# An adaptive-norm transformer block with two attention branches and gated convolutional feed-forward

A Trainium2 kernel in Tile, and a series of changes to it. Each change is traced through the code, then its result is given.

The kernel first normalises and modulates `x` and projects the first branch's queries, keys and values under `tc.manual_schedule()`. After that a `Stream` loads weights, splits them into high and low F32R parts and issues the remaining projection matmuls; each `stream.mm` step, or each half of one in `mm_fm`, raises `stream.events` by one and calls `tick()`, so tick n is the call made at event n. On these ticks generators such as `moba_pair`, `stick_pair`, `modulation` and the `put` functions issue their work between the matmuls. PSUM is divided into three `mm` banks for projections, four `sm` banks for scores and transposes and one `pp` bank for attention outputs. Tiles that share a tag pass a slot on in the order of their first writes, and data dependencies follow the order in which the code issues the instructions.

## The inputs

The reference program's inputs, by name, type and shape:

~~~text
x: float32 [1, 256, 1024]
c: float32 [1, 1024]
w_ada: float32 [1, 1024, 6144]
b_ada: float32 [1, 6144]
g_mix: float32 [1, 1024]
w_in: float32 [1, 1024, 5120]
w_br_moba: float32 [1, 512, 1024]
w_br_sb: float32 [1, 512, 1024]
w_out: float32 [1, 1024, 1024]
rel_bias: float32 [8, 32]
g_ffn: float32 [1, 1024]
w_up: float32 [1, 1024, 5632]
w_conv: float32 [1, 3, 5632]
b_conv: float32 [1, 5632]
w_down: float32 [1, 2816, 1024]
g_final: float32 [1024]
~~~

## The kernel

This version passes the check below.

~~~python
import math
from contextlib import ExitStack
import concourse.bass as bass
import concourse.tile as tile
from concourse import mybir
from concourse.masks import make_identity
from concourse._compat import with_exitstack
F32 = mybir.dt.float32
F32R = mybir.dt.float32r
AF = mybir.ActivationFunctionType
ALU = mybir.AluOpType
AX = mybir.AxisListType
PSUM = bass.MemoryType.PSUM
DRAM = bass.MemoryType.DRAM
P = 128
D = 1024
KT = D // P
S = 256
NT = S // P
HD = 64
NH = 8
HW = NH * HD
NHP = NH // 2
DFF = 2816
NF = DFF // P
BUCKETS = 32
MAXD = 128
EPS = 1e-6
NEG = -1e30
def bucket_ranges():
    half = BUCKETS // 2
    def bucket(n):
        if n < half:
            return n
        v = half + int(math.log(n / half) / math.log(MAXD / half) * (BUCKETS - half) + 1e-9)
        return min(v, BUCKETS - 1)
    out = {}
    for n in range(S):
        b = bucket(n)
        lo, hi = out.get(b, (n, n))
        out[b] = (min(lo, n), max(hi, n))
    return out
@with_exitstack
def block_kernel(ctx: ExitStack, tc: tile.TileContext, x, c, w_ada, b_ada, g_mix, w_in, w_br_moba,
                 w_br_sb, w_out, rel_bias, g_ffn, w_up, w_conv, b_conv, w_down, g_final, out):
    nc = tc.nc
    x = x[0]
    out = out[0]
    w_ada, w_in, w_up, w_down, w_out = w_ada[0], w_in[0], w_up[0], w_down[0], w_out[0]
    w_br_moba, w_br_sb, w_conv = w_br_moba[0], w_br_sb[0], w_conv[0]
    start = ExitStack()
    start.enter_context(tc.manual_schedule())
    const = ctx.enter_context(tc.tile_pool(name="const", bufs=1))
    rawp = ctx.enter_context(tc.tile_pool(name="rawp", bufs=3))
    whp = ctx.enter_context(tc.tile_pool(name="whp", bufs=6))
    wlp = ctx.enter_context(tc.tile_pool(name="wlp", bufs=6))
    adap = ctx.enter_context(tc.tile_pool(name="adap", bufs=2))
    small = ctx.enter_context(tc.tile_pool(name="small", bufs=2))
    mm = ctx.enter_context(tc.tile_pool(name="mm", bufs=3, space=PSUM))
    pp = ctx.enter_context(tc.tile_pool(name="pp", bufs=1, space=PSUM))
    sm = ctx.enter_context(tc.tile_pool(name="sm", bufs=4, space=PSUM))
    dram = ctx.enter_context(tc.tile_pool(name="dram", bufs=1, space=DRAM))
    att_scope = ExitStack()
    att = att_scope.enter_context(tc.tile_pool(name="att", bufs=1))
    aw = att_scope.enter_context(tc.tile_pool(name="aw", bufs=1))
    def bank(pool, name):
        return pool.tile([P, 512], F32, tag="bank", name=name)
    def slot(tag, shape, dtype, name):
        return const.tile(shape, dtype, tag=tag, name=name)
    cr = const.tile([KT, P], F32, name="cr")
    nc.sync.dma_start(cr, c.rearrange("o (r p) -> (o r) p", p=P))
    xs = []
    for t in range(NT):
        xt = slot(f"x{t}", [P, D], F32, f"x{t}")
        nc.scalar.dma_start(xt, x[t * P:(t + 1) * P, :])
        xs.append(xt)
    nc.scalar.preload_act_table_set("natural_log_exp_and_others")
    ones = const.tile([P, P], F32, name="ones")
    nc.vector.memset(ones, 1.0)
    neghalf = const.tile([P, 1], F32, name="neghalf")
    nc.vector.memset(neghalf, -0.5)
    ident = const.tile([P, P], F32, name="ident")
    nc.gpsimd.affine_select(ident, ones, pattern=[[1, P]], base=0, channel_multiplier=-1,
                            compare_op=ALU.is_equal, fill=0.0)
    ca = const.tile([P, KT], F32, name="ca")
    ce = const.tile([P, KT], F32, name="ce")
    cps = bank(sm, "cps")
    nc.tensor.transpose(cps[:, :KT], cr, ident[:KT, :KT])
    nc.scalar.activation(ce, cps[:, :KT], AF.Exp, scale=-1.0)
    nc.vector.tensor_scalar(ce, ce, 1.0, None, op0=ALU.add)
    nc.vector.reciprocal(ce, ce)
    nc.vector.tensor_mul(ca, ce, cps[:, :KT])
    warm = bank(sm, "warm")
    def warm_up(n):
        for _ in range(n):
            nc.tensor.matmul(warm[:, 0:P], ones, ident, start=True, stop=True)
    warm_up(24)
    def rstd_of(ss, name):
        ms = small.tile([P, 1], F32, tag="ms", name=f"ms_{name}")
        if ss.shape[1] == 2:
            nc.vector.tensor_add(ms, ss[:, 0:1], ss[:, 1:2])
            nc.vector.tensor_scalar(ms, ms, 1.0 / D, EPS, op0=ALU.mult, op1=ALU.add)
        else:
            nc.vector.tensor_scalar(ms, ss, 1.0 / D, EPS, op0=ALU.mult, op1=ALU.add)
        r = small.tile([P, 1], F32, tag="rstd", name=f"rstd_{name}")
        nc.gpsimd.tensor_tensor(r, ms, neghalf, op=ALU.pow)
        return r
    def raw_tile(name):
        return rawp.tile([P, 2048], F32, tag="raw", name=f"raw_{name}")
    def split(t, a, n, name, lo=None):
        wh = whp.tile([P, 1024], F32R, tag="wh", name=f"wh_{name}")
        wl = wlp.tile([P, 1024], F32R, tag="wl", name=f"wl_{name}")
        nc.scalar.copy(wh[:, :n], t[:, a:a + n])
        (lo or nc.vector).tensor_sub(wl[:, :n], t[:, a:a + n], wh[:, :n].bitcast(F32))
        return wh, wl
    def hilo(hi, lo, src_, scale=None):
        if scale is None:
            nc.scalar.copy(hi, src_)
            nc.vector.tensor_sub(lo, src_, hi.bitcast(F32))
        else:
            nc.scalar.activation(hi, src_, AF.Copy, scale=scale)
            nc.vector.scalar_tensor_tensor(lo, src_, scale, hi.bitcast(F32), op0=ALU.mult,
                                           op1=ALU.subtract)
    def tiles(*ts):
        def at(k):
            for t in ts:
                if k < t.shape[1]:
                    return t[:, k, :]
                k -= t.shape[1]
        return at
    def mm3(ps, xh, xl, k, t, wh, wl, c0, first, last):
        sl = slice(t * P, (t + 1) * P)
        n = ps.shape[-1]
        for i, (sx, w) in enumerate(((xh, wh), (xh, wl), (xl, wh))):
            nc.tensor.matmul(ps, sx(k)[:, sl], w[:, c0:c0 + n], start=first and i == 0, stop=last and i == 2)
    LOOK, PAIRS, RAWS = 2, 6, 3
    class Stage:
        def __init__(self, nm, kts, loader, xh, xl, finish, fm=False):
            self.nm, self.kts, self.loader = nm, kts, loader
            self.xh, self.xl, self.finish = xh, xl, finish
            self.fm = fm
            self.ps = [None] * NT
    class Stream:
        def __init__(self):
            self.units, self.raws = [], []
            self.banks, self.four = 0, False
            self.loaded = self.split_ = 0
            self.left, self.w = {}, {}
            self.events = 0
            self.on_pool = ()
        def add(self, st):
            first = len(self.units)
            for k0 in range(0, st.kts, 4):
                n = min(4, st.kts - k0)
                self.raws.append((st, k0, n, len(self.units)))
                for kk in range(0, n, 2):
                    self.left[len(self.units)] = NT
                    self.units.append((st, k0 + kk, len(self.raws) - 1, kk))
            return range(first, len(self.units))
        def ahead(self, u):
            while self.loaded < len(self.raws) and self.loaded < RAWS + self.raw_done():
                st, k0, n, _ = self.raws[self.loaded]
                t = raw_tile(f"{st.nm}_{k0}")
                st.loader(t[:, :n * 512].rearrange("p (k f) -> p k f", f=512), k0, n)
                self.w[("raw", self.loaded)] = t
                self.loaded += 1
            oldest = min((v for v, l in self.left.items() if l), default=len(self.units))
            if self.split_ < len(self.units) and self.split_ <= u + LOOK and self.split_ < oldest + PAIRS \
                    and self.units[self.split_][2] < self.loaded:
                st, k0, ri, kk = self.units[self.split_]
                self.w[self.split_] = split(self.w[("raw", ri)], kk * 512, 1024, f"{st.nm}_{k0}",
                                            nc.gpsimd if self.split_ in self.on_pool else None)
                self.split_ += 1
                return True
            return False
        def raw_done(self):
            return self.units[self.split_][2] if self.split_ < len(self.units) else len(self.raws)
        def bank(self, name):
            self.banks += self.four
            return bank(pp if self.four and self.banks % 4 == 0 else mm, name)
        def mm(self, t, u):
            st, k0, _, _ = self.units[u]
            while self.ahead(u):
                pass
            w = self.w[u]
            if t is None:
                return self.mm_fm(u, w)
            if k0 == 0:
                st.ps[t] = self.bank(f"ps_{st.nm}_{t}")
            for kk in range(2):
                mm3(st.ps[t], st.xh, st.xl, k0 + kk, t, w[0], w[1], kk * 512, k0 + kk == 0, k0 + kk == st.kts - 1)
            self.left[u] -= 1
            if k0 + 2 == st.kts:
                tasks.append([0, st.finish(t, st.ps[t])])
            self.events += 1
            tick()
        def mm_fm(self, u, w):
            st, k0, _, _ = self.units[u]
            first, last = k0 == 0, k0 + 2 == st.kts
            prods = [(kk, sx, wi) for kk in range(2) for sx, wi in ((st.xh, w[0]), (st.xh, w[1]), (st.xl, w[0]))]
            if first:
                st.ps = [None, None]
            def product(n, f):
                kk, sx, wi = prods[n]
                nc.tensor.matmul(st.ps[f // 2][:, f % 2 * S:(f % 2 + 1) * S],
                                 wi[:, kk * 512 + f * P:kk * 512 + (f + 1) * P], sx(k0 + kk),
                                 start=first and n == 0 and f % 2 == 0, stop=last and n == 5 and f % 2 == 1)
            for half in range(2):
                if first:
                    st.ps[half] = self.bank(f"ps_{st.nm}_{half}")
                if first or last:
                    for n in range(6):
                        for f in (2 * half, 2 * half + 1):
                            product(n, f)
                else:
                    for n in range(3 * half, 3 * half + 3):
                        for f in range(4):
                            product(n, f)
                self.left[u] -= 1
                if last:
                    tasks.append([0, st.finish(None, (half, st.ps[half]))])
                self.events += 1
                tick()
    pin = tc.keep_in_program_order
    tasks = []
    def tick():
        for task in list(tasks):
            task[0] -= 1
            if task[0] < 0:
                try:
                    task[0] = (next(task[1]) or 1) - 1
                except StopIteration:
                    tasks.remove(task)
    def drain():
        while tasks:
            tick()
    def spawn(gen, delay=0):
        tasks.append([delay, gen])
    stream = Stream()
    def together(us):
        for u in us:
            for t in (None,) if stream.units[u][0].fm else range(NT):
                stream.mm(t, u)
    def staggered(us, lag):
        us = list(us)
        for i in range(len(us) + lag):
            if i >= lag:
                stream.mm(1, us[i - lag])
            if i < len(us):
                stream.mm(0, us[i])
    def columns(wv, c0):
        def loader(dst, k0, n):
            nc.sync.dma_start(dst, wv[k0 * P:(k0 + n) * P, c0:c0 + 512].rearrange("(k p) f -> p k f", p=P))
        return loader
    def norm1(t):
        sq = slot(f"xn{t}", [P, D], F32, f"sq{t}")
        ss = small.tile([P, 1], F32, tag="ss1", name=f"ss1_{t}")
        nc.scalar.activation(sq, xs[t], AF.Square, accum_out=ss)
        r = rstd_of(ss, f"n1_{t}")
        nc.vector.tensor_scalar(xs[t][:, :S], xs[t][:, :S], r, None, op0=ALU.mult)
        return r
    hh = slot("hh", [P, KT, S], F32R, "hh")
    hl = slot("hl", [P, KT, S], F32R, "hl")
    rrow = slot("row2", [NH, 512], F32, "rrow")
    rdram = dram.tile([NH, 512], F32, name="rdram")
    trif = slot("trif", [P, P], F32, "trif")
    def bias_rows():
        nc.gpsimd.memset(rrow, NEG)
        for b, (n0, n1) in bucket_ranges().items():
            n = n1 - n0 + 1
            nc.gpsimd.tensor_copy(rrow[:, 255 - n1:256 - n0], rb[:, b:b + 1].to_broadcast([NH, n]))
        nc.gpsimd.dma_start(rdram, rrow)
        nc.gpsimd.affine_select(trif, ones, pattern=[[-1, P]], base=0, channel_multiplier=1,
                                compare_op=ALU.is_ge, fill=0.0)
    def bias_load():
        nc.gpsimd.dma_start(toep, bass.AP(tensor=rdram.tensor, offset=rdram.offset,
                                          ap=[[1, P], [512, NH], [1, S]]))
        yield 1
    onesr = const.tile([P, P], F32R, name="onesr")
    tri = const.tile([P, P], F32R, name="tri")
    toep = att.tile([P, NH, S], F32, tag="gb", name="toep")
    QA, KA, VA, QB, KB, VB, GA, GB = 0, 512, 1024, 1536, 2048, 2560, 3072, 4096
    M = [8, 0, 0, 0, 0, 0, 0, 0]
    KV, KV0 = [4, 4, 5, 6, 7, 7, 7, 7], [5, 4]
    psqk = [bank(mm if i else pp, f"pA{i}") for i in range(4)]
    psv = [bank(sm, f"pV{t}") for t in range(NT)]
    def ada_slot(j):
        if j % 3 == 2:
            return att.tile([P, 2048], F32, tag="gc", name=f"ada{j}")
        return slot(("h2h", "h2l")[j % 3], [P, 2048], F32, f"ada{j}")
    def ada_load(j):
        raw = ada_slot(j)
        for i in range(2):
            nc.sync.dma_start(raw[:, i * D:(i + 1) * D].rearrange("p (k f) -> p k f", f=P),
                              w_ada[:, i * D + j * P:i * D + (j + 1) * P].rearrange("(k p) f -> p k f", p=P))
        return raw.rearrange("p (i k f) -> p i k f", i=2, f=P)
    def win_load(j):
        raw = raw_tile(f"wA{j}")
        nc.sync.dma_start(raw[:, :1536], w_in[j * P:(j + 1) * P, QA:QA + 1536])
        return raw
    def kv(j, i):
        return KV0[i] if j == 0 else KV[j]
    def ada_mac(j, wk, acc=None, parts=slice(0, 2)):
        if acc is None:
            acc = small.tile([P, 2, P], F32, tag="acc0", name=f"acc0_{j}")
        a = acc[:, parts, :]
        for k in range(kv(j, parts.start)):
            if k == 0:
                nc.vector.tensor_scalar(a, wk[:, parts, 0, :], ca[:, 0:1], None, op0=ALU.mult)
            else:
                nc.vector.scalar_tensor_tensor(a, wk[:, parts, k, :], ca[:, k:k + 1], a, op0=ALU.mult, op1=ALU.add)
        return acc
    def transposes(j, ps, ts=range(NT)):
        for t in ts:
            nc.tensor.transpose(ps[:, t * P:(t + 1) * P], xs[t][:, j * P:(j + 1) * P], ident)
    def sums(j, ps, wk):
        for i in range(2):
            for k in range(kv(j, i), KT):
                nc.tensor.matmul(ps[:, S + i:S + i + 1], wk[:, i, k, :], ca[:, k:k + 1],
                                 start=i == 0 and k == kv(j, 0), stop=False)
    def acc_sums(j, ps, acc, parts=(0, 1)):
        for i in parts:
            nc.tensor.matmul(ps[:, S + i:S + i + 1], acc[:, i, :], ones[:, 0:1], start=False, stop=i == 1)
    def products(j, wp):
        def qk(n, f):
            nc.tensor.matmul(psqk[f // 2][:, f % 2 * S:(f % 2 + 1) * S], wp[0][n == 2][:, f * P:(f + 1) * P],
                             (hh, hl, hh)[n][:, j, :], start=j == 0 and n == 0 and f % 2 == 0,
                             stop=j == KT - 1 and n == 2 and f % 2 == 1)
        def v(n, t):
            nc.tensor.matmul(psv[t], (hh, hl, hh)[n][:, j, t * P:(t + 1) * P], wp[1][n == 2][:, 0:512],
                             start=j == 0 and n == 0, stop=j == KT - 1 and n == 2)
        if j == KT - 1:
            for b in (0, 2, 1, 3):
                for n in range(3):
                    for f in (2 * b, 2 * b + 1):
                        qk(n, f)
                        yield
            for t in range(NT):
                for n in range(3):
                    v(n, t)
                    yield
            return
        for n in range(3):
            for f in range(KT):
                qk(n, f)
                yield
            for t in range(NT):
                v(n, t)
                yield
    def run(gen, n=None):
        while n is None or n > 0:
            if next(gen, gen) is gen:
                return
            n = None if n is None else n - 1
    def modulated(j, ps):
        ab = small.tile([P, 2], F32, tag="ab", name=f"ab_{j}")
        nc.vector.tensor_scalar(ab[:, 0:1], ps[:, S + 1:S + 2], b1[:, 8 + j:9 + j], gmix[:, j:j + 1],
                                op0=ALU.add, op1=ALU.mult)
        nc.vector.tensor_scalar(ab[:, 1:2], ps[:, S:S + 1], vc[:, j:j + 1], None, op0=ALU.add)
        hf = small.tile([P, 512], F32, tag="hf", name=f"hf_{j}", bufs=3)[:, :S]
        nc.scalar.activation(hf, ps[:, :S], AF.Identity, bias=ab[:, 1:2], scale=ab[:, 0:1])
        nc.scalar.copy(hh[:, j, :], hf)
        return hf
    wks = {0: ada_load(0)}
    vr = const.tile([108, P], F32, name="vr")
    for a, e, v in ((0, 48, b_ada), (48, 56, g_mix), (56, 64, g_ffn), (64, 108, b_conv)):
        nc.sync.dma_start(vr[a:e], v.rearrange("o (r p) -> (o r) p", p=P))
    rb = const.tile([NH, BUCKETS], F32, name="rb")
    nc.sync.dma_start(rb, rel_bias)
    wws = {0: win_load(0)}
    for j in (1, 2):
        wks[j] = ada_load(j)
    wws[1] = win_load(1)
    r1 = [norm1(0)]
    acc0 = ada_mac(0, wks[0], parts=slice(0, 1))
    r1.append(norm1(1))
    ada_mac(0, wks[0], acc0, slice(1, 2))
    vps = bank(sm, "vps")
    nc.tensor.transpose(vps[:, :108], vr, ident[:108, :108])
    vc = const.tile([P, 108], F32, name="vc")
    nc.scalar.copy(vc, vps[:, :108])
    b1 = const.tile([P, 48], F32, name="b1")
    nc.vector.tensor_scalar(b1, vc[:, 0:48], 1.0, None, op0=ALU.add)
    gmix, gffn, bconv = vc[:, 48:56], vc[:, 56:64], vc[:, 64:108]
    bias_rows()
    spawn(bias_load(), 6)
    def w_hi(j):
        wh = whp.tile([P, 1024], F32R, tag="wh", name=f"whA{j}"), whp.tile([P, 1024], F32R, tag="wh", name=f"whB{j}")
        for i, a, n in ((0, 0, 512), (0, 512, 512), (1, 0, 512)) if j == 0 else ((0, 0, 1024), (1, 0, 512)):
            nc.scalar.copy(wh[i][:, a:a + n], wws[j][:, i * 1024 + a:i * 1024 + a + n])
            yield wh
    def w_lo(j, wh):
        wl = wlp.tile([P, 1024], F32R, tag="wl", name=f"wlA{j}"), wlp.tile([P, 1024], F32R, tag="wl", name=f"wlB{j}")
        def piece(eng, i, a, n):
            eng.tensor_sub(wl[i][:, a:a + n], wws[j][:, i * 1024 + a:i * 1024 + a + n], wh[i][:, a:a + n].bitcast(F32))
        piece(nc.gpsimd, 1, 0, 512)
        return [(wh[i], wl[i]) for i in range(2)], [lambda: piece(nc.vector, 0, 0, 1024)]
    def h_lo(j, hf):
        (nc.gpsimd if j > 1 else nc.vector).tensor_sub(hl[:, j, :], hf, hh[:, j, :].bitcast(F32))
    def load_on(j):
        if j + 3 < KT:
            wks[j + 3] = ada_load(j + 3)
        if j + 2 < KT:
            wws[j + 2] = win_load(j + 2)
    ps = bank(sm, "h1_0")
    transposes(0, ps)
    sums(0, ps, wks[0])
    acc_sums(0, ps, acc0, (0,))
    acc_sums(0, ps, acc0, (1,))
    warm_up(8)
    wh = w_hi(0)
    next(wh)
    hf = modulated(0, ps)
    wh = list(wh)[-1]
    for j in range(KT):
        if j + 1 < KT:
            acc = ada_mac(j + 1, wks[j + 1])
        h_lo(j, hf)
        wp, fill = w_lo(j, wh)
        if j == 0:
            fill += [lambda t=t: nc.vector.tensor_scalar(xs[t][:, S:], xs[t][:, S:], r1[t], None, op0=ALU.mult)
                     for t in range(NT)]
        for f in fill:
            f()
        todo = products(j, wp)
        if j + 1 < KT:
            run(todo, M[j])
            ps = bank(sm, f"h1_{j + 1}")
            transposes(j + 1, ps)
            sums(j + 1, ps, wks[j + 1])
            acc_sums(j + 1, ps, acc)
            wh = list(w_hi(j + 1))[-1]
            hf = modulated(j + 1, ps)
        run(todo)
        load_on(j)
        if j == 3:
            nc.scalar.copy(onesr, ones)
            nc.scalar.copy(tri, trif)
        tick()
    start.close()
    drain()
    def tokens(tp, n, back):
        tp = tp[:, 0:n * P].rearrange("p (a b) -> p a b", a=n)
        return tp[:, :, ::-1] if back else tp
    class QK:
        def __init__(self):
            self.q, self.k = {}, {}
        def place(self, tile_, at, what, pairs, ps, back=False):
            for i, hp in enumerate(pairs):
                getattr(self, what)[hp] = tile_[:, at + i, :], tile_[:, KT // 2 + at + i, :]
            n = len(pairs)
            hilo(*(tile_[:, m:m + n, :].rearrange("p a (b c) -> p (a b) c", c=P) for m in (at, KT // 2 + at)),
                 tokens(ps, 2 * n, back), 0.125 if what == "q" else None)
            yield 1
    def v_operand(nm):
        vh = att.tile([P, NT, HW], F32R, tag="vh", name=f"{nm}h")
        vl = att.tile([P, NT, HW], F32R, tag="vl", name=f"{nm}l")
        def put(t, ps):
            hilo(vh[:, t, :], vl[:, t, :], ps)
            yield 1
        return vh, vl, put
    def pv(ph, pl, vh, vl, hp, oh, ol, nm):
        po = bank(pp, f"po_{nm}")
        o = po.rearrange("p (h s) -> p h s", h=2)
        cols = slice(hp * P, (hp + 1) * P)
        seq = ((vh, ph), (vh, pl), (vl, ph))
        for i, (v, p_) in enumerate(seq):
            nc.tensor.matmul(o, v[:, 0, cols], p_[:, :, 0:S], start=i == 0, stop=False)
        for i, (v, p_) in enumerate(seq):
            nc.tensor.matmul(o[:, :, P:S], v[:, 1, cols], p_[:, :, S:S + P], start=False, stop=i == 2)
        yield 1
        for h in range(2):
            rows = slice(h * HD, (h + 1) * HD)
            hilo(oh[rows, hp, :], ol[rows, hp, :], po[rows, h * S:(h + 1) * S])
    def pair_scores(kind, hp, qk, blocks, nm):
        (qh, ql), (kh, kl) = qk.q[hp], qk.k[hp]
        ps = [bank(sm, f"{nm}_{2 * hp + e}") for e in range(2)]
        for q, k, cs in blocks:
            for i, (q_, k_) in enumerate(((qh, kh), (qh, kl), (ql, kh))):
                for e in range(2):
                    rows = slice(e * HD, (e + 1) * HD)
                    a, b = (q_[rows, q], k_[rows, k]) if kind == "q" else (k_[rows, k], q_[rows, q])
                    nc.tensor.matmul(ps[e][:, cs], a, b, start=i == 0, stop=i == 2)
        return ps
    W = S + P
    parts = (slice(0, S), slice(S, W))
    def pair_tile(tag, nm, dtype=F32):
        return aw.tile([P, 2, W], dtype, tag=tag, name=nm, bufs=2 if tag in ("zs", "ph") else 1)
    def moba_pair(hp, qk, v, oh, ol):
        ps = pair_scores("q", hp, qk, ((slice(P, S), slice(0, S), parts[0]), (slice(0, P), slice(0, P), parts[1])), "s")
        yield 2
        sb = pair_tile("zs", f"sb_{hp}")
        mx = small.tile([P, 4], F32, tag="mx", name=f"mx_{hp}")
        su = small.tile([P, 4], F32, tag="su", name=f"su_{hp}")
        each = [(e, i, cs, slice(2 * e + i, 2 * e + i + 1)) for e in range(2) for i, cs in enumerate(parts)]
        for e, i, cs, m in each:
            nc.vector.tensor_tensor_reduce(sb[:, e, cs], ps[e][:, cs], toep[:, 2 * hp + e, i * P:S], 1.0, NEG, ALU.add,
                                           ALU.max, mx[:, m])
        nc.vector.tensor_scalar(mx, mx, -1.0, None, op0=ALU.mult)
        yield 2
        for e, i, cs, m in each:
            nc.scalar.activation(sb[:, e, cs], sb[:, e, cs], AF.Exp, bias=mx[:, m], accum_out=su[:, m])
        yield 3
        nc.vector.reciprocal(su, su)
        for e, i, cs, m in each:
            nc.scalar.activation(sb[:, e, cs], sb[:, e, cs], AF.Copy, scale=su[:, m])
        yield 2
        ph, pl = pair_tile("ph", f"ph_{hp}", F32R), pair_tile("pl", f"pl_{hp}", F32R)
        tps = []
        for e in range(2):
            tp = bank(sm, f"pt_{hp}{e}")
            for i, c0 in enumerate((S, 0, P)):
                nc.tensor.transpose(tp[:, i * P:(i + 1) * P], sb[:, e, c0:c0 + P], ident)
            back = tokens(tp, 3, True)
            hi, lo = (x_[:, e, :].rearrange("p (a b) -> p a b", a=3) for x_ in (ph, pl))
            nc.scalar.copy(hi, back)
            tps.append((hi, lo, back))
        yield 2
        for hi, lo, back in tps:
            nc.vector.tensor_sub(lo, back, hi.bitcast(F32))
        yield 2
        heads_done.extend((hp, hp))
        yield from pv(ph, pl, v[0], v[1], hp, oh, ol, f"m{hp}")
    def past(t):
        d = t.rearrange("p e (a b) -> p e a b", b=P)
        for e in range(2):
            x_ = d[:, e, 0:3:2, :]
            nc.gpsimd.affine_select(x_, x_, pattern=[[0, 2], [1, P]], base=0, channel_multiplier=-1,
                                    compare_op=ALU.is_gt, fill=NEG)
    def stick_pair(hp, qk, v, oh, ol):
        z = pair_scores("k", hp, qk, ((slice(0, S), slice(0, P), parts[0]), (slice(P, S), slice(P, S), parts[1])), "z")
        yield 1
        zs = pair_tile("zs", f"zs_{hp}")
        for e in range(2):
            nc.scalar.copy(zs[:, e, :], z[e][:, 0:W])
        past(zs)
        yield 2
        t = pair_tile("t", f"t_{hp}")
        if hp == 0:
            pin(nc.scalar.preload_act_table_set("natural_log_exp_and_others"))
        nc.scalar.activation(t, zs, AF.Abs)
        nc.scalar.activation(t, t, AF.Exp, scale=-1.0)
        nc.scalar.activation(t, t, AF.Ln, bias=1.0)
        yield 3
        nc.vector.scalar_tensor_tensor(t, zs, 0.0, t, op0=ALU.max, op1=ALU.add)
        kh_, kl_ = pair_tile("kh", f"lkh_{hp}", F32R), pair_tile("kl", f"lkl_{hp}", F32R)
        nc.scalar.copy(kh_, t)
        yield 2
        nc.vector.tensor_sub(kl_, t, kh_.bitcast(F32))
        yield 3
        cu = [bank(sm, f"cu_{2 * hp + e}")[:, 0:W] for e in range(2)]
        for e in range(2):
            for i, r in enumerate((kl_, kh_)):
                nc.tensor.matmul(cu[e], tri, r[:, e, :], start=i == 0, stop=False)
                nc.tensor.matmul(cu[e][:, P:S], onesr, r[:, e, S:W], start=False, stop=i == 1)
        yield 2
        for e in range(2):
            nc.vector.tensor_sub(zs[:, e, :], zs[:, e, :], cu[e])
        nc.scalar.activation(zs, zs, AF.Exp)
        ph, pl = pair_tile("ph", f"ah_{hp}", F32R), pair_tile("pl", f"al_{hp}", F32R)
        nc.scalar.copy(ph, zs)
        yield 3
        nc.vector.tensor_sub(pl, zs, ph.bitcast(F32))
        yield 2
        heads_done.extend((hp, hp))
        yield from pv(ph, pl, v[0], v[1], hp, oh, ol, f"s{hp}")
    def heads(kind, qk, v, oh, ol, starts):
        for hp in range(NHP):
            while stream.events < starts[hp]:
                yield 1
            spawn(kind(hp, qk, v, oh, ol))
    def acc_tile(nm):
        return slot("row2", [P, D], F32, f"acc_{nm}") if nm != "gtf" else ffn.tile([P, D], F32, name="acc_gtf")
    def ada_part(base, nm, starts):
        acc = acc_tile(nm)
        w = []
        def mac(k):
            if k == 0:
                nc.vector.tensor_scalar(acc, w[k], ca[:, 0:1], None, op0=ALU.mult)
            else:
                nc.vector.scalar_tensor_tensor(acc, w[k], ca[:, k:k + 1], acc, op0=ALU.mult, op1=ALU.add)
        for k in range(KT):
            while stream.events < starts[k]:
                yield 1
            w.append(adap.tile([P, D], F32, tag="ada", name=f"ada_{nm}{k}"))
            pin(nc.sync.dma_start(w[k], w_ada[k * P:(k + 1) * P, base:base + D]))
            if k:
                mac(k - 1)
        yield 3
        mac(KT - 1)
        return acc
    def bcast_part(base, nm, g, starts, halves):
        nc.gpsimd.dma_start(g[0:1, :], b_ada[:, base:base + D])
        acc = yield from ada_part(base, nm, starts)
        nc.vector.tensor_add(acc[0:1, :], acc[0:1, :], g[0:1, :])
        if halves:
            parts = [adap.tile([P, D], F32R, tag="ada", name=f"bc_{nm}{i}") for i in range(2)]
            hilo(parts[0], parts[1], acc)
        yield 1
        for i in range(2):
            ps = bank(sm, f"bc_{nm}{i}")
            if not halves:
                nc.tensor.matmul(ps, ones, acc[:, i * 512:(i + 1) * 512], start=True, stop=True)
            for n, part in enumerate(parts if halves else ()):
                nc.tensor.matmul(ps, onesr, part[:, i * 512:(i + 1) * 512], start=n == 0, stop=n == 1)
            nc.scalar.copy(g[:, i * 512:(i + 1) * 512], ps)
            yield 1
    gt_m = slot("row1", [P, D], F32, "gt_m")
    ab2 = const.tile([P, 2, KT], F32, name="ab2")
    def modulation(starts):
        yield from bcast_part(2 * D, "gtm", gt_m, starts[0:KT], False)
        for i, nm in enumerate(("shf", "scf")):
            acc = yield from ada_part((3 + i) * D, nm, starts[(i + 1) * KT:])
            yield 3
            ps = bank(sm, f"ps_{nm}")
            for j in range(KT):
                nc.tensor.matmul(ps[:, j:j + 1], acc[:, j * P:(j + 1) * P], ones[:, 0:1], start=True, stop=True)
            if i == 0:
                nc.vector.tensor_add(ab2[:, 1, :], ps[:, :KT], vc[:, 24:32])
            else:
                nc.vector.tensor_add(ab2[:, 0, :], ps[:, :KT], b1[:, 32:40])
                nc.vector.tensor_mul(ab2[:, 0, :], ab2[:, 0, :], gffn)
            yield 1
    gates = {}
    def gate_put(i):
        def put(t, ps):
            g = i // 2
            if g not in gates:
                gates[g] = att.tile([P, NT, D], F32, tag=("ga", "gc")[g], name=f"gate{g}")
            gt = gates[g][:, t, i % 2 * 512:(i % 2 + 1) * 512]
            if i < 2:
                nc.scalar.activation(gt, ps, AF.Tanh, scale=0.5)
            else:
                nc.scalar.copy(gt, ps)
                while len(heads_done) < 2 * NHP:
                    yield 1
                pin(nc.scalar.activation(gt, gt, AF.Tanh, scale=0.5))
            yield 1
        return put
    heads_done = []
    qka, qkb = QK(), QK()
    va, vb = v_operand("va"), None
    ta = [slot(s_, [P, KT, S], F32R, f"{x_}a") for x_, s_ in (("q", "h2h"), ("k", "h2l"))]
    for i in range(2):
        spawn(qka.place(ta[0], 2 * i, "q", (2 * i, 2 * i + 1), psqk[i], True))
        spawn(qka.place(ta[1], 2 * i, "k", (2 * i, 2 * i + 1), psqk[2 + i]))
    for t in range(NT):
        spawn(va[2](t, psv[t]), 2)
    oah, oal = (slot(f"x{i}", [P, NHP, S], F32R, f"oa{i}") for i in range(2))
    obh, obl = (slot(f"xn{i}", [P, NHP, S], F32R, f"ob{i}") for i in range(2))
    def pairs_loader(p0):
        def loader(dst, k0, n):
            for i, c0 in enumerate((QB, KB)):
                nc.sync.dma_start(dst[:, :, i * 256:(i + 1) * 256],
                                  w_in[k0 * P:(k0 + n) * P, c0 + p0 * P:c0 + p0 * P + 256]
                                  .rearrange("(k p) f -> p k f", p=P))
        return loader
    tb = {}
    def pairs_put(p0):
        def put(t, ps):
            if p0 not in tb:
                tb[p0] = (att.tile([P, KT, S], F32R, tag="gb", name="qk01") if p0 == 0
                          else slot("h2h", [P, KT, S], F32R, "qk23"))
            i, ps = ps
            yield from qkb.place(tb[p0], 2 * i, "qk"[i], (p0, p0 + 1), ps)
        return put
    vbs = []
    def vb_put(t, ps):
        if not vbs:
            vbs.extend(v_operand("vb"))
        yield from vbs[2](t, ps)
    def gate_stage(i):
        return Stage(f"gate{i}", KT, columns(w_in, GA + i * 512), tiles(hh), tiles(hl), gate_put(i))
    front = [gate_stage(0), gate_stage(1)] + [
        Stage("qkb0", KT, pairs_loader(0), tiles(hh), tiles(hl), pairs_put(0), fm=True),
        Stage("qkb2", KT, pairs_loader(2), tiles(hh), tiles(hl), pairs_put(2), fm=True),
        Stage("vb", KT, columns(w_in, VB), tiles(hh), tiles(hl), vb_put), gate_stage(2), gate_stage(3)]
    units = [stream.add(st) for st in front]
    zh = slot("hh", [P, KT, S], F32R, "zh")
    zl = slot("hl", [P, KT, S], F32R, "zl")
    def ya_put(i):
        def put(t, ps):
            g = gates[0][:, t, i * 512:(i + 1) * 512]
            nc.vector.scalar_tensor_tensor(g, g, 1.0, ps, op0=ALU.add, op1=ALU.mult)
            yield 3
        return put
    def yb_put(i):
        def put(t, ps):
            g0, g1 = (gates[g][:, t, i * 512:(i + 1) * 512] for g in range(2))
            nc.vector.scalar_tensor_tensor(g1, g1, 1.0, ps, op0=ALU.add, op1=ALU.mult)
            nc.vector.tensor_add(g0, g0, g1)
            if i == 1 and t == 1:
                for tt in range(NT):
                    xr[tt] = slot(f"x{tt}", [P, D], F32, f"xr{tt}")
                    nc.sync.dma_start(xr[tt], x[tt * P:(tt + 1) * P, :])
            yield 3
            tp = bank(sm, f"zt{t}{i}")
            for a in range(4):
                nc.tensor.transpose(tp[:, a * P:(a + 1) * P], g0[:, a * P:(a + 1) * P], ident)
            s4 = slice(4 * i, 4 * i + 4)
            tsl = slice(t * P, (t + 1) * P)
            hilo(zh[:, s4, tsl], zl[:, s4, tsl], tp.rearrange("p (a b) -> p a b", a=4), 0.5)
        return put
    xr, xn = [None] * NT, [None] * NT
    ss2 = [small.tile([P, 2], F32, tag="ss2", name=f"ss2_{t}") for t in range(NT)]
    h2 = []
    def residual(t, ps, sl, row, ss, e):
        nc.vector.tensor_mul(e, ps, row[:, sl])
        nc.vector.tensor_add(xr[t][:, sl], xr[t][:, sl], e)
        nc.scalar.activation(e, xr[t][:, sl], AF.Square, accum_out=ss)
    def out_put(i):
        def put(t, ps):
            with tc.high_priority(offset=0):
                if i == 0:
                    xn[t] = slot(f"xn{t}", [P, D], F32, f"xn{t}")
                sl = slice(i * 512, (i + 1) * 512)
                residual(t, ps, sl, gt_m, ss2[t][:, i:i + 1], xn[t][:, sl])
            if i == 0:
                return
            if not h2:
                h2.extend(slot(n, [P, KT, S], F32R, f"{n}_") for n in ("h2h", "h2l"))
            with tc.high_priority(offset=200):
                r = rstd_of(ss2[t], f"n2_{t}")
                for half in range(2):
                    sl = slice(half * 512, (half + 1) * 512)
                    nc.vector.tensor_scalar(xn[t][:, sl], xr[t][:, sl], r, None, op0=ALU.mult)
            yield 2
            tsl = slice(t * P, (t + 1) * P)
            tp = []
            for half in range(2):
                tp.append(bank(sm, f"h2t{t}{half}"))
                for a in range(4):
                    j = half * 4 + a
                    with tc.high_priority(offset=400):
                        nc.tensor.transpose(tp[half][:, a * P:(a + 1) * P], xn[t][:, j * P:(j + 1) * P], ident)
            for half in range(2):
                with tc.high_priority(offset=0):
                    hf = small.tile([P, 4, P], F32, tag="hf", name=f"h2f{t}{half}", bufs=3)
                    for a in range(4):
                        j = half * 4 + a
                        s_ = tp[half][:, a * P:(a + 1) * P]
                        if a % 2:
                            nc.vector.tensor_scalar(hf[:, a, :], s_, ab2[:, 0, j:j + 1], ab2[:, 1, j:j + 1],
                                                    op0=ALU.mult, op1=ALU.add)
                        else:
                            nc.scalar.activation(hf[:, a, :], s_, AF.Identity, bias=ab2[:, 1, j:j + 1],
                                                 scale=ab2[:, 0, j:j + 1])
                    s4 = slice(half * 4, half * 4 + 4)
                    hilo(h2[0][:, s4, tsl], h2[1][:, s4, tsl], hf)
        return put
    def h2_at(i):
        return lambda k: h2[i][:, k, :]
    y_units = [stream.add(Stage(f"ya{i}", NHP, columns(w_br_moba, i * 512), tiles(oah), tiles(oal), ya_put(i)))
               for i in range(2)]
    y_units += [stream.add(Stage(f"yb{i}", NHP, columns(w_br_sb, i * 512), tiles(obh), tiles(obl), yb_put(i)))
                for i in range(2)]
    out_units = [stream.add(Stage(f"out{i}", KT, columns(w_out, i * 512), tiles(zh), tiles(zl), out_put(i)))
                 for i in range(2)]
    def up_loader(g):
        def loader(dst, k0, n):
            for part in range(2):
                c0 = part * DFF + g * 256
                nc.sync.dma_start(dst[:, :, part * 256:(part + 1) * 256],
                                  w_up[k0 * P:(k0 + n) * P, c0:c0 + 256].rearrange("(k p) f -> p k f", p=P))
        return loader
    def up_put(g):
        ue, cv = [None] * NT, [None] * 2
        def put(t, ps):
            if t is not None:
                ue[t] = ffn.tile([P, 512], F32, tag="ue", name=f"ue{g}_{t}", bufs=2)
                nc.scalar.copy(ue[t], ps)
                if t == 0:
                    return
                yield 1
            for part in range(2) if t is not None else ps[:1]:
                cv[part] = ct = ffn.tile([P, 2, S], F32, tag="cv", name=f"cv{g}{part}", bufs=4)
                if t is None:
                    tp = ps[1]
                else:
                    tp = bank(sm, f"ut{g}{part}")
                    for b in range(2):
                        for tt in range(NT):
                            nc.tensor.transpose(tp[:, b * S + tt * P:b * S + (tt + 1) * P],
                                                ue[tt][:, part * 256 + b * P:part * 256 + (b + 1) * P], ident)
                for b in range(2):
                    fb = part * NF + 2 * g + b
                    nc.scalar.activation(ct[:, b, :], tp[:, b * S:(b + 1) * S], AF.Identity,
                                         bias=bconv[:, fb:fb + 1], scale=wc[:, 88 + fb:89 + fb])
                yield 1 if t is None else 6
                for b in range(2):
                    fb = part * NF + 2 * g + b
                    for d in (1, 2):
                        nc.vector.scalar_tensor_tensor(ct[:, b, d:], tp[:, b * S:(b + 1) * S - d],
                                                       wc[:, (2 - d) * 44 + fb:(2 - d) * 44 + fb + 1], ct[:, b, d:],
                                                       op0=ALU.mult, op1=ALU.add)
                if part == 0:
                    if t is None:
                        return
                    yield 1
            nc.scalar.activation(cv[1], cv[1], AF.Gelu_apprx_tanh)
            yield 1
            nc.vector.tensor_mul(cv[0], cv[0], cv[1])
            i, k = (0, 2 * g) if 2 * g < KT else (1, 2 * g - KT)
            nc.scalar.copy(ah[i][:, k:k + 2, :], cv[0])
            yield 1
            nc.vector.tensor_sub(al[i][:, k:k + 2, :], cv[0], ah[i][:, k:k + 2, :].bitcast(F32))
        return put
    def stacked(ts):
        def at(k):
            return ts[0][:, k, :] if k < KT else ts[1][:, k - KT, :]
        return at
    ah, al, ss3 = [], [], []
    up_units = [stream.add(Stage(f"up{g}", KT, up_loader(g), h2_at(0), h2_at(1), up_put(g), fm=g > 0))
                for g in range(NF // 2)]
    def down_put(i):
        def put(t, ps):
            n = len(down_parts[i])
            for a, w in down_parts[i]:
                col = pre[t][1]
                e = small.tile([P, 512], F32, tag="hf", name=f"fy{t}{a}", bufs=3)[:, :w]
                residual(t, ps[:, a - i * 512:a - i * 512 + w], slice(a, a + w), gt_f, ss3[t][:, col:col + 1], e)
                first = col == 0
                pre[t][1] += 1
                if first:
                    pre[t][2] = small.tile([P, 3], F32, tag="msx", name=f"ms3_{t}")
                ms = pre[t][2][:, col:col + 1]
                nc.vector.tensor_scalar(ms, ss3[t][:, col:col + 1], 1.0 / D, EPS if first else pre[t][0],
                                        op0=ALU.mult, op1=ALU.add)
                pre[t][0] = ms
            if i == 0:
                yo[t] = slot(f"xn{t}", [P, D], F32, f"yo{t}")
                nc.vector.tensor_mul(yo[t][:, 0:512], xr[t][:, 0:512], gfin[:, 0:512])
                return
            rs = small.tile([P, 1], F32, tag="rstd", name=f"rstd_n3_{t}")
            nc.gpsimd.tensor_tensor(rs, pre[t][0], neghalf, op=ALU.pow)
            nc.scalar.mul(yo[t][:, 0:512], yo[t][:, 0:512], rs)
            nc.sync.dma_start(out[t * P:(t + 1) * P, 0:512], yo[t][:, 0:512])
            nc.vector.scalar_tensor_tensor(yo[t][:, 512:], xr[t][:, 512:], rs, gfin[:, 512:], op0=ALU.mult,
                                           op1=ALU.mult)
            nc.scalar.dma_start(out[t * P:(t + 1) * P, 512:], yo[t][:, 512:])
            yield 1
        return put
    pre = [[None, 0, None] for _ in range(NT)]
    down_parts = [[(0, 512)], [(512, 256), (768, 256)]]
    yo = [None] * NT
    down_units = [stream.add(Stage(f"down{i}", NF, columns(w_down, i * 512), stacked(ah), stacked(al), down_put(i)))
                  for i in range(2)]
    stream.on_pool = up_units[0][0:2]
    spawn(modulation([3 + int(2.5 * i) for i in range(3 * KT)]))
    spawn(heads(moba_pair, qka, va, oah, oal, [2 + 5 * hp for hp in range(NHP)]))
    spawn(heads(stick_pair, qkb, vbs, obh, obl, [26, 31, 36, 41]))
    for us in units:
        together(us)
    together([u for us in y_units[:2] for u in us])
    staggered([u for us in y_units[2:] for u in us], 6)
    stream.four = True
    staggered([u for us in out_units for u in us], 4)
    att_scope.close()
    ffn = ctx.enter_context(tc.tile_pool(name="ffn", bufs=1))
    wcr = [slot("trif", [88, P], F32, "wcr0"), slot("wcr1", [44, P], F32, "wcr1")]
    wcf = w_conv.rearrange("k (r p) -> (k r) p", p=P)
    nc.gpsimd.dma_start(wcr[0], wcf[0:88])
    nc.gpsimd.dma_start(wcr[1], wcf[88:132])
    for l_, n in ((ah, "hh"), (al, "hl")):
        l_.append(slot(n, [P, KT, S], F32R, f"{n}_a0"))
        l_.append(ffn.tile([P, NF - KT, S], F32R, name=f"{n}_a1"))
    staggered(up_units[0], 4)
    wps = bank(sm, "wps")
    nc.tensor.transpose(wps[:, 0:88], wcr[0], ident[:88, :88])
    nc.tensor.transpose(wps[:, 88:132], wcr[1], ident[:44, :44])
    wc = const.tile([P, 132], F32, name="wc")
    nc.vector.tensor_copy(wc, wps[:, 0:132])
    gt_f = slot("row2", [P, D], F32, "gt_f")
    e0 = stream.events
    spawn(bcast_part(5 * D, "gtf", gt_f, [e0 + 6 * i for i in range(KT)], True))
    for us in up_units[1:]:
        together(us)
    gfin = slot("row1", [P, D], F32, "gfin")
    nc.gpsimd.dma_start(gfin, bass.AP(tensor=g_final.tensor, offset=g_final.offset, ap=[[0, P], [1, D]]))
    ss3.extend(small.tile([P, 3], F32, tag="ss3", name=f"ss3_{t}") for t in range(NT))
    together(down_units[0])
    staggered(down_units[1], 4)
    drain()
_INS = ['x', 'c', 'w_ada', 'b_ada', 'g_mix', 'w_in', 'w_br_moba', 'w_br_sb', 'w_out', 'rel_bias', 'g_ffn',
        'w_up', 'w_conv', 'b_conv', 'w_down', 'g_final']
_OUTS = [((1, 256, 1024), 'float32')]
def kernel(**inputs):
    import numpy as _np
    import concourse.bacc as _bacc
    import concourse.tile as _tile
    from concourse import mybir as _mybir
    from concourse.bass_utils import run_bass_kernel_spmd as _run
    nc = _bacc.Bacc("TRN2", target_bir_lowering=False, num_devices=1)
    arrays, args = {}, []
    for name in _INS:
        a = _np.ascontiguousarray(inputs[name])
        arrays[f"in_{name}_dram"] = a
        args.append(nc.dram_tensor(f"in_{name}_dram", a.shape, _mybir.dt.from_np(a.dtype), kind="ExternalInput").ap())
    for i, (shape, dtype) in enumerate(_OUTS):
        dt = _mybir.dt.from_np(_np.dtype(dtype))
        args.append(nc.dram_tensor(f"out_{i}_dram", shape, dt, kind="ExternalOutput").ap())
    with _tile.TileContext(nc) as tc:
        block_kernel(tc, *args)
    r = _run(nc, [arrays], core_ids=[0])
    got = tuple(r.results[0][f"out_{i}_dram"] for i in range(len(_OUTS)))
    return got[0]
~~~

## The check

Each version is built for the chip and then run in the instruction-level simulator with its race detector on. The run must end, and the outputs must be finite and agree with the reference within bounds. A version can fail by a data race (a PSUM bank conflict among them), a semaphore race, a deadlock, NaN or inf, wrong values, a read of memory that it has not written, or a refusal by the build. The simulator fills memory that was never written with NaN and refuses most reads of bytes that still belong to an earlier tile. Tile gives a tile its slot at its first write; tiles of one tag take their slots in the order in which the code first writes them, while other ready work may be reordered; a deadlock over slots is found when the kernel is built.

## Change 1, to the kernel above

~~~diff
--- before.py
+++ after.py
@@ -671,10 +671,9 @@
         yield from vbs[2](t, ps)
     def gate_stage(i):
         return Stage(f"gate{i}", KT, columns(w_in, GA + i * 512), tiles(hh), tiles(hl), gate_put(i))
-    front = [gate_stage(0), gate_stage(1)] + [
-        Stage("qkb0", KT, pairs_loader(0), tiles(hh), tiles(hl), pairs_put(0), fm=True),
-        Stage("qkb2", KT, pairs_loader(2), tiles(hh), tiles(hl), pairs_put(2), fm=True),
-        Stage("vb", KT, columns(w_in, VB), tiles(hh), tiles(hl), vb_put), gate_stage(2), gate_stage(3)]
+    front = [Stage("qkb0", KT, pairs_loader(0), tiles(hh), tiles(hl), pairs_put(0), fm=True), gate_stage(0),
+             Stage("qkb2", KT, pairs_loader(2), tiles(hh), tiles(hl), pairs_put(2), fm=True),
+             Stage("vb", KT, columns(w_in, VB), tiles(hh), tiles(hl), vb_put)] + [gate_stage(i) for i in (1, 2, 3)]
     units = [stream.add(st) for st in front]
     zh = slot("hh", [P, KT, S], F32R, "zh")
     zl = slot("hl", [P, KT, S], F32R, "zl")
~~~

The change reorders `front` so that `qkb0` runs first, then `gate0`, `qkb2` and `vb`, with gate stages 1 to 3 last. Two things are to be checked: whether every `moba_pair` read of `toep` can complete while `qk01` waits for the `gb` slot and holds `mm` banks, and whether `vb` takes the `vh` and `vl` slots only after the last `pv` read of `va`.

`qkb0` has four units of two events, so `pairs_put(0)` writes `qk01` at ticks 7 and 8. The `moba_pair` starts 2, 7, 12 and 17 put the reads of `toep` at ticks 5, 10, 15 and 20. `gb` has one buffer, and every access of `toep` must end before `qk01` gets it. Until then `ps_qkb0_0` and `ps_qkb0_1` hold two of three `mm` banks, `ps_gate0_0` takes the third and `ps_gate0_1` waits. The pairs read `ta`, placed at tick 1, and use `sm`, `pp` and `aw`; `bc_gtm0`, the next other user of `sm`, comes only at tick 24. No read of `toep` needs an `mm` bank or a streamed weight, so all four complete and the wait ends.

`vb` is now the fourth stage, events 25 to 32, so `vb_put` runs at ticks 31 and 32. `pv` reads `va` at ticks 16, 21, 26 and 31. At tick 31 the last pair stands before `vb_put` in `tasks`, so its read is issued first, and `vh` and `vl` change owner after it.

Verdict: it passes the check.

Result: the version passed the check.

## Change 2, to the kernel above

This one passes the check and is taken as given; a later change starts from it.

~~~diff
--- before.py
+++ after.py
@@ -286,7 +286,7 @@
     psv = [bank(sm, f"pV{t}") for t in range(NT)]
     def ada_slot(j):
         if j % 3 == 2:
-            return att.tile([P, 2048], F32, tag="gc", name=f"ada{j}")
+            return att.tile([P, 2048], F32, tag="qk01", name=f"ada{j}")
         return slot(("h2h", "h2l")[j % 3], [P, 2048], F32, f"ada{j}")
     def ada_load(j):
         raw = ada_slot(j)
@@ -503,7 +503,7 @@
         yield 3
         nc.vector.reciprocal(su, su)
         for e, i, cs, m in each:
-            nc.scalar.activation(sb[:, e, cs], sb[:, e, cs], AF.Copy, scale=su[:, m])
+            nc.gpsimd.tensor_scalar(sb[:, e, cs], sb[:, e, cs], su[:, m], 1.0, op0=ALU.mult, op1=ALU.mult)
         yield 2
         ph, pl = pair_tile("ph", f"ph_{hp}", F32R), pair_tile("pl", f"pl_{hp}", F32R)
         tps = []
@@ -526,26 +526,23 @@
         for e in range(2):
             x_ = d[:, e, 0:3:2, :]
             nc.gpsimd.affine_select(x_, x_, pattern=[[0, 2], [1, P]], base=0, channel_multiplier=-1,
-                                    compare_op=ALU.is_gt, fill=NEG)
+                                    compare_op=ALU.is_gt, fill=0.0)
     def stick_pair(hp, qk, v, oh, ol):
         z = pair_scores("k", hp, qk, ((slice(0, S), slice(0, P), parts[0]), (slice(P, S), slice(P, S), parts[1])), "z")
         yield 1
         zs = pair_tile("zs", f"zs_{hp}")
         for e in range(2):
             nc.scalar.copy(zs[:, e, :], z[e][:, 0:W])
-        past(zs)
-        yield 2
         t = pair_tile("t", f"t_{hp}")
-        if hp == 0:
-            pin(nc.scalar.preload_act_table_set("natural_log_exp_and_others"))
         nc.scalar.activation(t, zs, AF.Abs)
         nc.scalar.activation(t, t, AF.Exp, scale=-1.0)
         nc.scalar.activation(t, t, AF.Ln, bias=1.0)
+        yield 4
+        nc.vector.scalar_tensor_tensor(t, zs, 0.0, t, op0=ALU.max, op1=ALU.add)
+        past(t)
+        kh_, kl_ = pair_tile("kh", f"lkh_{hp}", F32R), pair_tile("kl", f"lkl_{hp}", F32R)
+        nc.gpsimd.tensor_scalar(kh_, t, 1.0, 1.0, op0=ALU.mult, op1=ALU.mult)
         yield 3
-        nc.vector.scalar_tensor_tensor(t, zs, 0.0, t, op0=ALU.max, op1=ALU.add)
-        kh_, kl_ = pair_tile("kh", f"lkh_{hp}", F32R), pair_tile("kl", f"lkl_{hp}", F32R)
-        nc.scalar.copy(kh_, t)
-        yield 2
         nc.vector.tensor_sub(kl_, t, kh_.bitcast(F32))
         yield 3
         cu = [bank(sm, f"cu_{2 * hp + e}")[:, 0:W] for e in range(2)]
@@ -557,9 +554,10 @@
         for e in range(2):
             nc.vector.tensor_sub(zs[:, e, :], zs[:, e, :], cu[e])
         nc.scalar.activation(zs, zs, AF.Exp)
+        past(zs)
         ph, pl = pair_tile("ph", f"ah_{hp}", F32R), pair_tile("pl", f"al_{hp}", F32R)
-        nc.scalar.copy(ph, zs)
-        yield 3
+        nc.gpsimd.tensor_scalar(ph, zs, 1.0, 1.0, op0=ALU.mult, op1=ALU.mult)
+        yield 4
         nc.vector.tensor_sub(pl, zs, ph.bitcast(F32))
         yield 2
         heads_done.extend((hp, hp))
@@ -621,22 +619,24 @@
                 nc.vector.tensor_add(ab2[:, 0, :], ps[:, :KT], b1[:, 32:40])
                 nc.vector.tensor_mul(ab2[:, 0, :], ab2[:, 0, :], gffn)
             yield 1
-    gates = {}
+    gates, done = {}, []
     def gate_put(i):
         def put(t, ps):
             g = i // 2
             if g not in gates:
-                gates[g] = att.tile([P, NT, D], F32, tag=("ga", "gc")[g], name=f"gate{g}")
-            gt = gates[g][:, t, i % 2 * 512:(i % 2 + 1) * 512]
-            if i < 2:
-                nc.scalar.activation(gt, ps, AF.Tanh, scale=0.5)
-            else:
-                nc.scalar.copy(gt, ps)
-                while len(heads_done) < 2 * NHP:
-                    yield 1
-                pin(nc.scalar.activation(gt, gt, AF.Tanh, scale=0.5))
+                gates[g] = att.tile([P, NT, D], F32, tag=("ga", "gb")[g], name=f"gate{g}")
+            nc.scalar.copy(gates[g][:, t, i % 2 * 512:(i % 2 + 1) * 512], ps)
+            done.append((i, t))
             yield 1
         return put
+    def sigmoids():
+        while len(heads_done) < 2 * NHP:
+            yield 1
+        for g in range(2):
+            for t in range(NT):
+                while (2 * g + 1, t) not in done:
+                    yield 1
+                pin(nc.scalar.activation(gates[g][:, t, :], gates[g][:, t, :], AF.Sigmoid))
     heads_done = []
     qka, qkb = QK(), QK()
     va, vb = v_operand("va"), None
@@ -659,7 +659,7 @@
     def pairs_put(p0):
         def put(t, ps):
             if p0 not in tb:
-                tb[p0] = (att.tile([P, KT, S], F32R, tag="gb", name="qk01") if p0 == 0
+                tb[p0] = (att.tile([P, KT, S], F32R, tag="qk01", name="qk01") if p0 == 0
                           else slot("h2h", [P, KT, S], F32R, "qk23"))
             i, ps = ps
             yield from qkb.place(tb[p0], 2 * i, "qk"[i], (p0, p0 + 1), ps)
@@ -681,13 +681,13 @@
     def ya_put(i):
         def put(t, ps):
             g = gates[0][:, t, i * 512:(i + 1) * 512]
-            nc.vector.scalar_tensor_tensor(g, g, 1.0, ps, op0=ALU.add, op1=ALU.mult)
+            nc.vector.tensor_mul(g, g, ps)
             yield 3
         return put
     def yb_put(i):
         def put(t, ps):
             g0, g1 = (gates[g][:, t, i * 512:(i + 1) * 512] for g in range(2))
-            nc.vector.scalar_tensor_tensor(g1, g1, 1.0, ps, op0=ALU.add, op1=ALU.mult)
+            nc.vector.tensor_mul(g1, g1, ps)
             nc.vector.tensor_add(g0, g0, g1)
             if i == 1 and t == 1:
                 for tt in range(NT):
@@ -699,7 +699,7 @@
                 nc.tensor.transpose(tp[:, a * P:(a + 1) * P], g0[:, a * P:(a + 1) * P], ident)
             s4 = slice(4 * i, 4 * i + 4)
             tsl = slice(t * P, (t + 1) * P)
-            hilo(zh[:, s4, tsl], zl[:, s4, tsl], tp.rearrange("p (a b) -> p a b", a=4), 0.5)
+            hilo(zh[:, s4, tsl], zl[:, s4, tsl], tp.rearrange("p (a b) -> p a b", a=4))
         return put
     xr, xn = [None] * NT, [None] * NT
     ss2 = [small.tile([P, 2], F32, tag="ss2", name=f"ss2_{t}") for t in range(NT)]
@@ -847,8 +847,9 @@
                   for i in range(2)]
     stream.on_pool = up_units[0][0:2]
     spawn(modulation([3 + int(2.5 * i) for i in range(3 * KT)]))
-    spawn(heads(moba_pair, qka, va, oah, oal, [2 + 5 * hp for hp in range(NHP)]))
-    spawn(heads(stick_pair, qkb, vbs, obh, obl, [26, 31, 36, 41]))
+    spawn(heads(moba_pair, qka, va, oah, oal, [5 + 5 * hp for hp in range(NHP)]))
+    spawn(heads(stick_pair, qkb, vbs, obh, obl, [25 + 5 * hp for hp in range(NHP)]))
+    spawn(sigmoids())
     for us in units:
         together(us)
     together([u for us in y_units[:2] for u in us])
~~~

## Change 3, to the kernel above

~~~diff
--- before.py
+++ after.py
@@ -286,7 +286,7 @@
     psv = [bank(sm, f"pV{t}") for t in range(NT)]
     def ada_slot(j):
         if j % 3 == 2:
-            return att.tile([P, 2048], F32, tag="gc", name=f"ada{j}")
+            return att.tile([P, 2048], F32, tag="qk01", name=f"ada{j}")
         return slot(("h2h", "h2l")[j % 3], [P, 2048], F32, f"ada{j}")
     def ada_load(j):
         raw = ada_slot(j)
~~~

The change gives every third `ada_slot` tile the tag `qk01` instead of `gc` in the `att` pool, leaving the tags of `gate1` and the `qk01` tile as they were. Two things are to be checked: whether all tags of `att` fit in SBUF together with `aw` and the other open pools, and whether `ada5` overwrites the slot only after every read of `ada2`.

`att` keeps one buffer per tag. `toep` and the tile named `qk01` both carry the tag `gb`, `gate1` carries `gc` and `gate0` carries `ga`, at 8 KiB per partition each; `vh` and `vl` take 4 KiB each. `ada2` and `ada5`, [P, 2048] in F32, now have a tag that no other tile shares, while `gc` must stay for `gate1`. `att` grows from 32 to 40 KiB.

Before it stand `rawp`, `whp` and `wlp` with 24 KiB each, `adap` with 8, `small` with about 8.5 and `const` with about 61.5, together about 150 KiB. `aw` needs two buffers each of `zs` and `ph` and one each of `t`, `kh`, `kl` and `pl`, eight times 3 KiB, or 24 KiB. The Trainium skill's page "SBUF — State Buffer" gives about 208 KiB usable; 150 + 40 + 24 is 214, so `aw` finds only about 18 KiB.

`load_on(2)` loads `ada5` after iteration j = 1 has issued every read of `ada2`, so that order is right, but the build stops at the pool `aw`.

Verdict: the build refuses it.

Result: the version was refused by the build.

~~~text
ValueError: Not enough space for pool "aw" with 24 kb per partition, max_allocated=0 in MemoryType.SB. There was 17.84375 kb per partition left
  Pool allocated at kernel.py:65
  line 903, in kernel: block_kernel(tc, *args)
~~~

## Change 4, to the kernel above

~~~diff
--- before.py
+++ after.py
@@ -533,11 +533,7 @@
         zs = pair_tile("zs", f"zs_{hp}")
         for e in range(2):
             nc.scalar.copy(zs[:, e, :], z[e][:, 0:W])
-        past(zs)
-        yield 2
         t = pair_tile("t", f"t_{hp}")
-        if hp == 0:
-            pin(nc.scalar.preload_act_table_set("natural_log_exp_and_others"))
         nc.scalar.activation(t, zs, AF.Abs)
         nc.scalar.activation(t, t, AF.Exp, scale=-1.0)
         nc.scalar.activation(t, t, AF.Ln, bias=1.0)
~~~

The change removes from `stick_pair` the `past(zs)` call, the two-tick yield after it, and the pinned activation-table preload for the first pair. Two things are to be checked: whether diagonal-block entries outside the causal range still contribute nothing to `t`, `cu` and `ph`, and whether the `Abs`, `Exp` and `Ln` activations run with a table set that holds them.

`past` has no other call in the kernel, and it alone masks this branch: it writes `NEG` into diagonal blocks 0 and 2 wherever the key is not below the query, 8256 entries per block and head. From `NEG` the following lines make `t` zero and the last `Exp` zero. Without it `zs` keeps raw scores there. `t` becomes their softplus, which is positive, and the `tri` product adds it to `cu` for every key up to the block's end. `ph` then holds a positive `exp(zs - cu)` for keys at and after the query. Query 0, which had no key, now weights 128, and earlier keys of other queries lose weight. `pv` multiplies the full blocks, so `obh` and `obl` are wrong.

One set holds `Abs` and both `Exp` and `Ln`. The Trainium skill's page "ScalarE: Activation LUTs" states that a compiler pass puts a load before each activation that needs one, so the dropped preload changes no value. The missing mask does: `yb_put` carries finite, wrong sums into the output.

Verdict: it gives wrong values.

Result: the version gave wrong values.

~~~text
output 0 (1, 256, 1024): relative error 3.832e-01 (under 2e-2 is asked for); farthest at (0, 197, 840): 2.443355083465576 for -1.6140918731689453
~~~

## Change 5, on top of change 2

~~~diff
--- before.py
+++ after.py
@@ -671,10 +671,9 @@
         yield from vbs[2](t, ps)
     def gate_stage(i):
         return Stage(f"gate{i}", KT, columns(w_in, GA + i * 512), tiles(hh), tiles(hl), gate_put(i))
-    front = [gate_stage(0), gate_stage(1)] + [
-        Stage("qkb0", KT, pairs_loader(0), tiles(hh), tiles(hl), pairs_put(0), fm=True),
-        Stage("qkb2", KT, pairs_loader(2), tiles(hh), tiles(hl), pairs_put(2), fm=True),
-        Stage("vb", KT, columns(w_in, VB), tiles(hh), tiles(hl), vb_put), gate_stage(2), gate_stage(3)]
+    front = [Stage("qkb0", KT, pairs_loader(0), tiles(hh), tiles(hl), pairs_put(0), fm=True), gate_stage(0),
+             Stage("qkb2", KT, pairs_loader(2), tiles(hh), tiles(hl), pairs_put(2), fm=True),
+             Stage("vb", KT, columns(w_in, VB), tiles(hh), tiles(hl), vb_put)] + [gate_stage(i) for i in (1, 2, 3)]
     units = [stream.add(st) for st in front]
     zh = slot("hh", [P, KT, S], F32R, "zh")
     zl = slot("hl", [P, KT, S], F32R, "zl")
~~~

The change reorders `front` so that `qkb0` comes first, then `gate0`, `qkb2` and `vb`, with gate stages 1 to 3 last. Two things are to be checked: whether `vb` takes the `vh` and `vl` slots only after the last `moba_pair` has read `va`, without a cycle of waits, and whether the `qk01` slot is free of `ada5` when `pairs_put` first writes it.

`vb` now covers events 25 to 32, so `vb_put` runs at ticks 31 and 32, while the `moba_pair` starts 5, 10, 15 and 20 put the `pv` reads of `va` at ticks 19, 24, 29 and 34. The last read follows `vb_put` in the code. `vh` and `vl` have one buffer each, and every access of `va` must end before `vb` gets them. Meanwhile `ps_vb_0` and `ps_vb_1` hold two `mm` banks, `ps_gate1_0` the third, and `ps_gate1_1` waits. The last `pv` needs the `pp` bank, `ph` and `pl` from earlier pairs, and two `sm` banks behind `bc_gtm0`, `bc_gtm1` and the first stick scores. Those scores leave by the copy into `zs`, and `bc_gtm0` rests on loads issued by tick 20. None of this needs `vb` or an `mm` bank that `vb` or `gate1` holds, so there is no circle.

Besides `qk01`, only `ada2` and `ada5` use that tag. `ada_mac` and `sums` read `ada5` in iteration j = 4, before `start.close()`; `pairs_put(0)` first writes at tick 7, into a slot already free.

Verdict: it passes the check.

Result: the version passed the check.

## Change 6, to the kernel above

~~~diff
--- before.py
+++ after.py
@@ -628,7 +628,7 @@
             if g not in gates:
                 gates[g] = att.tile([P, NT, D], F32, tag=("ga", "gc")[g], name=f"gate{g}")
             gt = gates[g][:, t, i % 2 * 512:(i % 2 + 1) * 512]
-            if i < 2:
+            if i < 3:
                 nc.scalar.activation(gt, ps, AF.Tanh, scale=0.5)
             else:
                 nc.scalar.copy(gt, ps)
~~~

The change makes gate stage 2 apply `Tanh` straight from PSUM, as stages 0 and 1 do, leaving only stage 3 with the copy and deferred activation. Two things are to be checked: whether both halves of `gates[1]` hold the tanh of half the projection, applied once, before `yb_put` reads them, and whether `Tanh` and the interleaved `stick_pair` activations each run with a table set that holds them.

Gate stage 2 finishes its rows at ticks 47 and 48 and creates `gates[1]`; `AF.Tanh` with `scale=0.5` now goes from `ps` into columns 0 to 511. Stage 3 finishes at ticks 55 and 56 and copies into columns 512 to 1023. `heads_done` reached 8 at tick 31, when the fourth `moba_pair` issued its `pv`, so the `while` falls through and the pinned `Tanh` follows at the same tick. Its operand `gt` covers only `i % 2 * 512` onward, so it never touches stage 2's half. `yb_put` first reads the left half at tick 66 and the right half at tick 68. Both halves hold the tanh of half the projection, applied once.

`stick_pair` issues `Abs`, `Exp` and `Ln` at ticks 30, 35, 40 and 45 and its last `Exp` at tick 55, among these `Tanh` instructions, with one preload for pair 0. The Trainium skill's page "ScalarE: Activation LUTs" says that a compiler pass places a load before every activation that needs one. The interleaving can therefore cost switches but changes no value.

Verdict: it passes the check.

Result: the version passed the check.

## Change 7, on top of change 5

~~~diff
--- before.py
+++ after.py
@@ -533,7 +533,11 @@
         zs = pair_tile("zs", f"zs_{hp}")
         for e in range(2):
             nc.scalar.copy(zs[:, e, :], z[e][:, 0:W])
+        past(zs)
+        yield 2
         t = pair_tile("t", f"t_{hp}")
+        if hp == 0:
+            pin(nc.scalar.preload_act_table_set("natural_log_exp_and_others"))
         nc.scalar.activation(t, zs, AF.Abs)
         nc.scalar.activation(t, t, AF.Exp, scale=-1.0)
         nc.scalar.activation(t, t, AF.Ln, bias=1.0)
~~~

The change adds to `stick_pair` an early `past(zs)`, a two-tick yield and a pinned table preload, while keeping the later `past(t)` and `past(zs)` calls. Two things are to be checked: whether masked entries are zero in `t` before `kh_` and in `zs` before `ph`, given the early fill of 0.0, and whether every write of `obh` and `obl` is issued before the `yb` stages read them.

`past` fills with 0.0, so the early call leaves masked `zs` at 0 and `t` there becomes ln 2 after `Abs`, `Exp`, `Ln` and the maximum. `past(t)` comes after that `scalar_tensor_tensor` and before the line that writes `kh_`, so `kh_` and `kl_` take zero for every key not below the query. In a diagonal block `cu` sums keys from k upward, all masked when k is masked, so it is 0 there and `exp(zs - cu)` is 1. `past(zs)` follows that `Exp` and precedes the write of `ph`, which gets zero. Block 1 is never masked and its values do not change.

The added `yield 2` moves each later step by two ticks. Pair hp spawns at tick 25+5hp and issues its scores one tick later, `cu` at 39+5hp, `pv` at 47+5hp and the `hilo` into `obh` and `obl` at 48+5hp. The last pair writes at tick 63. Seven front stages of eight events and two `ya` stages of four end at event 64, so the first `yb` matmul is issued after all of these writes.

Verdict: it passes the check.

Result: the version passed the check.
